# A change to a kernel

A Trainium2 kernel in Tile. Each change is traced through the code before it is run; then its result is given, and at the end why.

## The inputs

From the reference program:

~~~python
D_MODEL = 1024
BATCH = 1
SEQ = 256
DEPTH = 2
N_A_LAYERS = DEPTH // 2
N_B_LAYERS = DEPTH - N_A_LAYERS
MLSTM_HEADS = 4
MLSTM_INNER = 2 * D_MODEL
MLSTM_HEAD_DIM = MLSTM_INNER // MLSTM_HEADS
CONV_WIDTH = 4
MLSTM_CHUNK = 128
ATTN_HEADS = 16
ATTN_HEAD_DIM = D_MODEL // ATTN_HEADS
MOBA_BLOCK = 256
MOBA_TOPK = 3
MOBA_QCHUNK = 32
N_EXPERTS = 16
N_GROUPS = 4
EXPERTS_PER_GROUP = N_EXPERTS // N_GROUPS
MOE_TOPK = 2
D_FF_EXPERT = 512
MOE_ROW_BLOCK = 256
DEEPNORM_ALPHA = (2.0 * DEPTH) ** 0.25
DEEPNORM_BETA = (8.0 * DEPTH) ** -0.25
LN_EPS = 1e-5
N_MOD_PER_LAYER = 6
kernel_name = 'hybrid_mlstm_moba_groupmoe'
~~~

The reference program's inputs, by name, type and shape:

~~~text
x: float32 [1, 256, 1024]
c: float32 [1, 1024]
w_ada: float32 [1024, 14336]
b_ada: float32 [14336]
ln_g: float32 [2, 2, 1024]
ln_b: float32 [2, 2, 1024]
a_w_in: float32 [1, 1024, 4096]
a_conv_w: float32 [1, 4, 2048]
a_conv_b: float32 [1, 2048]
a_wq: float32 [1, 4, 512, 512]
a_wk: float32 [1, 4, 512, 512]
a_wv: float32 [1, 4, 512, 512]
a_w_if: float32 [1, 2048, 8]
a_b_if: float32 [1, 8]
a_gn_g: float32 [1, 2048]
a_skip: float32 [1, 2048]
a_w_out: float32 [1, 2048, 1024]
b_w_kv: float32 [1024, 2048]
b_wq: float32 [1, 1024, 1024]
b_wo: float32 [1, 1024, 1024]
moe_w_router: float32 [1024, 16]
moe_b_router: float32 [16]
moe_w_gate: float32 [2, 16, 1024, 512]
moe_w_up: float32 [2, 16, 1024, 512]
moe_w_down: float32 [2, 16, 512, 1024]
~~~

## The kernel

This version passes the check below. Parts that the changes do not touch are left out, as marked.

~~~python
from collections import deque
from contextlib import ExitStack
import numpy as np
import concourse.bass as bass
import concourse.tile as tile
from concourse import mybir
F32 = mybir.dt.float32
F32R = mybir.dt.float32r
BF16 = mybir.dt.bfloat16
I32 = mybir.dt.int32
AF = mybir.ActivationFunctionType
OP = mybir.AluOpType
AX = mybir.AxisListType
PSUM = bass.MemoryType.PSUM
P = 128
D = 1024
S = 256
NT = S // P
KD = D // P
DI = 2048
KI = DI // P
NH = 4
DH = DI // NH
AH = 16
E = 16
NG = 4
F = 512
SLOTS = 64
ALPHA = (2.0 * 2) ** 0.25
EPS = 1e-5
RING = 10
RING2 = 11
EXTRA = 4
RATE = (0.9, 1.2, 1.0)
ON_PE = (2, 4, 12, 6)
WA = 3
WB = 3
AHEAD = 100
FIRST = 300
POOL_LO = 1000
QZ = 3
LO_TAGS = ("yh", "yl", "aT", "shared")
SMALL = 1
FILL = 8, 2, 8
LEAD = 0, 0
PE_ORDER = 1, 0, 4, 3, 2
LAST = (0, 256), (256, 256), (512, 256), (768, 256)
PAST = 8
AT = 2, 6
BACC = dict(dynamic_dma_scratch_size=1024)
BIG = 1e30
def _columns(groups):
    at, span, o = {}, [], 0
    for g, names in enumerate(groups):
        o0 = o
        for n, w in names:
            at[n] = (g, o - o0, w)
            o += w
        span.append((o0, o - o0))
    return at, span, o
PC, PC_SPAN, NPC = _columns(((("c", KD), ("bada", 112), ("lng", 32), ("lnb", 32), ("wr", KD * E), ("br", E)),
                             (("cb", KI), ("gn", KI), ("skip", KI), ("cw", 4 * KI), ("wif", KI * 8), ("bif", 2))))
CS, CS_SPAN, NCS = _columns(((("ident", P), ("sel4", 1), ("iota", SLOTS), ("selr", E)),
                             (("hide", S), ("before", P), ("self", 12)), (("dist", 384),)))
def constants():
# ... lines 66 to 68 left out
    def put(name, v):
        g, o, w = CS[name]
        o += CS_SPAN[g][0]
        a[:, o:o + w] = v
# ... lines 73 to 78 left out
    put("iota", np.arange(SLOTS)[None, :])
    put("sel4", p % 32 == 0)
    m = np.zeros((P, 12))
    for g in range(4):
# ... lines 83 to 92 left out
class Blocks:
    def __init__(self, parts):
        self.parts = parts
    def __getitem__(self, key):
        p, k, n = key
        size = self.parts[0].shape[1]
        i, j = (k, k + 1) if isinstance(k, int) else (k.start, k.stop)
        assert (j - 1) // size == i // size
        return self.parts[i // size][p, i % size if isinstance(k, int) else slice(i % size, (j - 1) % size + 1), n]
def body(tc, **aps):
    with ExitStack() as ctx:
        _body(ctx, tc, **aps)
def _body(ctx, tc, x, w_ada, a_w_in, a_wq, a_wk, a_wv, a_w_out, b_w_kv, b_wq, b_wo, moe_w_gate, moe_w_up,
          moe_w_down, pc, rows, cst, out):
    nc = tc.nc
    V, A, G, T = nc.vector, nc.scalar, nc.gpsimd, nc.tensor
    keep = ctx.enter_context(tc.tile_pool(name="keep", bufs=1))
    small = ctx.enter_context(tc.tile_pool(name="small", bufs=2))
    ring = ctx.enter_context(tc.tile_pool(name="ring", bufs=RING * 2))
    psA = ctx.enter_context(tc.tile_pool(name="psA", bufs=4, space=PSUM))
    psB = ctx.enter_context(tc.tile_pool(name="psB", bufs=4, space=PSUM))
    def bankA(name):
        return psA.tile([P, 512], F32, tag="A", name=name)
    def bankB(name):
        return psB.tile([P, 512], F32, tag="B", name=name)
    cs = {0: keep.tile([P, CS_SPAN[0][1]], F32, name="cs")}
    pk = {0: keep.tile([P, PC_SPAN[0][1]], F32, name="pk")}
    xt = keep.tile([P, NT, D], F32, name="xt")
    rw = keep.tile([P, P], F32, name="rw")
    G.memset(rw, 0.0)
    nc.sync.dma_start(pk[0][:, 0:KD], pc[:, 0:KD])
    def load_x(q):
        nc.sync.dma_start(xt[:, :, 256 * q:256 * q + 256], x[:, 256 * q:256 * q + 256].rearrange("(t p) d -> p t d", p=P))
    def C(name):
        g, o, w = CS[name]
        return cs[g][:, o:o + w]
    def K(name):
        g, o, w = PC[name]
        return pk[g][:, o:o + w]
    def load_group(pool, tiles, spans, src, g, queue=A):
        o, w = spans[g]
        tiles[g] = pool.tile([P, w], F32, name=f"group{len(tiles)}_{w}")
        queue.dma_start(tiles[g], src[:, o:o + w])
    ident = C("ident")
    more, plan = deque(), deque()
    work = []
    count = [0]
    def piece(name, src):
        count[0] += 1
        src = src.rearrange("(k p) n -> p k n", p=P)
        _, k, n = src.shape
        m = min(1024 // n, k)
        parts = []
        for i in range(k // m):
            pool = ring
            if plan and plan[0]:
                pool = more[0]
                more.rotate(-1)
            plan.rotate(-1)
            parts.append(pool.tile([P, m, n], F32, tag="w", name=f"{name}_{i}"))
            nc.sync.dma_start(parts[i], src[:, m * i:m * i + m, :])
        return Blocks(parts)
    def more_rings(stack, n, name, lead, side=None):
        new = [stack.enter_context(tc.tile_pool(name=f"{name}{i}", bufs=1, side=side, reuse_waits="tile")) for i in range(n)]
        more.extendleft(new if side is None else new[::-1])
        make_plan(lead)
        def end():
            for p in new:
                more.remove(p)
            make_plan(0)
        stack.callback(end)
    def make_plan(lead):
        plan.clear()
        if more:
            lead = min(lead, len(more) - 1)
            n, m = 2 * RING + len(more) - lead, len(more) - lead
            plan.extend([1] * lead + [(i + 1) * m // n - i * m // n for i in range(n)])
    def room(name, n):
        return [ring.tile([P, 1024], F32, tag="w", name=f"{name}{i}") for i in range(n)]
    def cols(w, j, name):
        v = [piece(f"{name}_{i}", w[512 * i:512 * i + 512, 512 * j:512 * j + 512]) for i in range(2)]
        return lambda k: v[k // 4][:, k % 4:k % 4 + 2, :]
    turn = [0]
    def split(pool, src, name, dst=None):
        if dst is None:
            dst = pool.tile([P, 2, 2, 512], F32R, tag="whl", name=name)
        turn[0] += 1
        with tc.high_priority(AHEAD):
            A.copy(dst[:, 0], src)
            (G if turn[0] % POOL_LO == 0 else V).tensor_tensor(dst[:, 1], src, dst[:, 0].bitcast(F32), op=OP.subtract)
        return [(dst[:, 0, i, :], dst[:, 1, i, :]) for i in range(2)]
    def split_to(hi, lo, src):
        A.copy(hi, src)
        V.tensor_tensor(lo, src, hi.bitcast(F32), op=OP.subtract)
    def mm3(ps, l, r, start, stop):
        T.matmul(ps, l[0], r[0], start=start, stop=False, skip_group_check=True)
        T.matmul(ps, l[0], r[1], start=False, stop=False, skip_group_check=True)
        T.matmul(ps, l[1], r[0], start=False, stop=stop, skip_group_check=True)
    def dense_cm(pool, w, ks, act, banks, name, part=None):
        for i in range(0, len(ks), 2):
            if part is not None and i not in part:
                continue
            pump()
            ws = split(pool, w(ks[i]), f"{name}{ks[i]}")
            for z in range(2):
# ... lines 198 to 201 left out
                for c in range(4):
                    o = banks[c // 2][:, 256 * (c % 2):256 * (c % 2) + 256]
                    mm3(o, (hi[:, P * c:P * c + P], lo[:, P * c:P * c + P]), (h, l), i + z == 0 and c % 2 == 0, i + z == len(ks) - 1)
    def dense_tm(pool, w, ks, act, banks, name):
        for i in range(0, len(ks), 2):
            pump()
            ws = split(pool, w(ks[i]), f"{name}{ks[i]}")
            for z in range(2):
                if z:
                    pump()
                for t in range(NT):
                    mm3(banks[t], act(i + z, t), ws[z], i + z == 0, i + z == len(ks) - 1)
    mod = keep.tile([P, 14, KD], F32, name="mod")
    coef = keep.tile([P, 8, KD], F32, name="coef")
    csil = K("c")
    epsc = keep.tile([P, 1], F32, name="epsc")
    warm = keep.tile([P, 1], F32, name="warm")
    wr = keep.tile([P, KD * E + E], F32, name="wr")
    rb = keep.tile([P, 2 * E], F32, name="rb")
    G.memset(wr, 0.0)
    ones = keep.tile([P, 1], F32, name="ones")
# ... lines 223 to 227 left out
    before = keep.tile([P, P], BF16, name="before")
    onesq = keep.tile([P, 1], BF16, name="onesq")
    G.memset(onesq, 1.0)
    def shared(name):
        return keep.tile([P, 512], F32, tag="shared", name=name)
    def is_gate(j):
        return j < 12 and j % 3 == 2
    def ada_load(j, hf, i):
        return piece(f"ada{j}_{hf}_{i}", w_ada[512 * i:512 * i + 512, D * j + 512 * hf:D * j + 512 * hf + 512])
    def ada_sum(j, hf, red, accs):
        ps = bankB(f"adaps{j}_{hf}")
# ... lines 239 to 246 left out
        if not is_gate(j):
            mr = small.tile([P, 256], F32, tag="cv", name=f"mr{j}_{hf}")
# ... lines 249 to 258 left out
    def ada_columns(j, hf, mr):
        pt = bankB(f"adat{j}_{hf}")
        q = slice(64 * hf, 64 * hf + 64)
        for b in range(2):
            T.transpose(pt[:, 64 * b:64 * b + 64], mr[q, P * b:P * b + P], ident[q, q])
        k = 4 * hf
        V.tensor_tensor(mod[:, j, k:k + 4].rearrange("p (g b) -> p b g", b=2),
                        pt[:, 0:P].rearrange("p (b g z) -> p b g z", b=2, g=2)[:, :, :, 0],
                        K("bada")[:, 8 * j + k:8 * j + k + 4].rearrange("p (g b) -> p b g", b=2), op=OP.add)
    def ada_end(j, hf, red, accs, delay):
        mr = ada_sum(j, hf, red, accs)
        for _ in range(delay):
            yield 0
        if not is_gate(j):
            ada_columns(j, hf, mr)
    def ada_steps(j, hf, nacc=1, delay=8):
        acc = [work[0].tile([P, 512], F32, tag="adacc", name=f"adacc{j}_{hf}_{i}") for i in range(nacc)]
# ... lines 276 to 286 left out
        for _ in range(delay):
            yield 0
        yield from ada_end(j, hf, ones.to_broadcast([P, 32]), acc, delay // 4)
    def ada_pe(j, hf, delay=2):
        ps = bankB(f"adapp{j}_{hf}")
# ... lines 292 to 296 left out
        pr = work[0].tile([P, 512], F32, tag="adacc", name=f"adapr{j}_{hf}")
        A.copy(pr, ps)
        yield 8
        for _ in range(delay):
            yield 0
        yield from ada_end(j, hf, C("sel4").to_broadcast([P, 32]), [pr], delay)
    def run_all(g):
        for _ in g:
            pass
# ... lines 306 to 308 left out
    def step(g):
        try:
            return next(g)
        except StopIteration:
            return None
    def pump():
        for p in list(tail):
            if step(p[1]) is None:
                tail.remove(p)
        rate[1] = min(rate[1] + rate[0], 4.0)
        while todo and rate[1] >= 1:
            r = step(todo[0][1])
            if r:
                rate[1] -= r
            else:
                tail.append(todo.popleft())
    def ada_all(js=range(14)):
        for q in (tail, todo):
            for p in [p for p in q if p[0] in js]:
                run_all(p[1])
                q.remove(p)
    def queue(js, r):
        rate[0] = r
        todo.extend((j, (ada_pe if j in ON_PE else ada_steps)(j, hf)) for j in js for hf in range(2))
    def gate_rows(j):
        gt = keep.tile([P, D], F32, tag="gate", name=f"gate{j}")
        for h in range(2):
            pg = bankB(f"adag{j}_{h}")
            for g in range(2):
                q = 2 * h + g
                T.matmul(pg[:, 256 * g:256 * g + 256], ident[:, 32 * q:32 * q + 1].to_broadcast([P, P]), gaterow[j],
                         start=True, stop=True)
            A.activation(gt[:, 512 * h:512 * h + 512], pg, AF.Identity, bias=ones)
        return gt
    def coefs(i, ln, jsh, ks=slice(0, KD)):
        sc = coef[:, 2 * i, :]
        sh = coef[:, 2 * i + 1, :]
        V.tensor_scalar(sc[:, ks], mod[:, jsh + 1, ks], 1.0, None, op0=OP.add)
        if ln is None:
            V.tensor_copy(sh[:, ks], mod[:, jsh, ks])
        else:
            V.tensor_tensor(sh, sc, K("lnb")[:, 8 * ln:8 * ln + 8], op=OP.mult)
            V.tensor_tensor(sh, sh, mod[:, jsh, :], op=OP.add)
            V.tensor_tensor(sc, sc, K("lng")[:, 8 * ln:8 * ln + 8], op=OP.mult)
        return sc, sh
    def before_moe(layer):
        jm = 6 * layer + 3
        ada_all((jm - 1, jm, jm + 1))
        gate = gate_rows(jm - 1)
        sc, sh = coefs(1, 2 * layer, jm)
        wk = K("wr").rearrange("p (k e) -> p k e", e=E)
        t = small.tile([P, 2, KD, E], F32, tag="cv", name=f"wrt{layer}")
        for z, m in enumerate((sc, sh)):
            V.tensor_tensor(t[:, z], wk, m.unsqueeze(2).to_broadcast([P, KD, E]), op=OP.mult)
        ps = bankB(f"rb{layer}")
        T.matmul(ps[:, 0:2 * KD * E], ones.to_broadcast([P, P]), t.rearrange("p z k e -> p (z k e)"), start=True, stop=True)
        V.tensor_reduce(rb.rearrange("p (z e) -> p z e", z=2), ps[:, 0:2 * KD * E].rearrange("p (z k e) -> p z e k", z=2, k=KD),
                        axis=AX.X, op=OP.add)
        V.scalar_tensor_tensor(wr[:, 0:KD * E].rearrange("p (k e) -> p k e", e=E), rb[:, 0:E].unsqueeze(1).to_broadcast([P, KD, E]),
                               -1.0 / D, t[:, 0], op0=OP.mult, op1=OP.add)
        return gate
    def ln_rows(ln, t, scale):
        for q in range(2):
            for h in range(2):
                A.activation(t[q][:, 512 * h:512 * h + 512], ln_bank(ln, q, h, bankB), AF.Copy, scale=scale)
        return t
    def ln_bank(ln, q, h, bank):
        pg = bank(f"lnps{ln}_{q}_{h}")
        for z in range(4):
            r = 32 * q + 8 * ln + 4 * h + z
            T.matmul(pg[:, P * z:P * z + P], ident[:, r:r + 1].to_broadcast([P, P]), rw, start=True, stop=True)
        return pg
    def transposed(src, name, k2):
        pt = bankB(f"{name}{k2}")
        for kk in range(2):
            k = 2 * k2 + kk
            for t in range(NT):
                T.transpose(pt[:, 256 * kk + P * t:256 * kk + P * t + P], src[:, t, P * k:P * k + P], ident)
        return pt
    def modulated(src, emit, name):
        for k2 in range(KD // 2):
            pt = transposed(src, name, k2)
            for kk in range(2):
                emit(2 * k2 + kk, pt[:, 256 * kk:256 * kk + 256], k2 % 2)
    def affine(dst, ps, sc, sh, k, odd):
        if odd:
            V.tensor_scalar(dst, ps, sc[:, k:k + 1], sh[:, k:k + 1], op0=OP.mult, op1=OP.add)
        else:
            A.activation(dst, ps, AF.Identity, bias=sh[:, k:k + 1], scale=sc[:, k:k + 1])
    def affine_split(hi, lo, sc, sh, nm):
        def emit(k, ps, odd):
            t = small.tile([P, S], F32, tag="cv", name=f"{nm}{k}")
            affine(t, ps, sc, sh, k, odd)
            split_to(hi[:, k, :], lo[:, k, :], t)
        return emit
    def preload(func):
        ins = A.activation(warm, epsc, func)
        tc.keep_in_program_order(ins)
        return ins.ins
    def rstd_of(dst, var):
        A.activation(dst, var, AF.Sqrt, bias=epsc)
        V.reciprocal(dst, dst)
    def add_gated(t, o, n, y, gate, name, dst=xt):
        c = slice(o, o + n)
        tmp = small.tile([P, 512], F32, tag="lntmp", name=f"lntmp{name}{t}{o}")[:, 0:n]
        V.tensor_tensor(tmp, y, gate[:, c], op=OP.mult)
        V.tensor_tensor(dst[:, t, c], dst[:, t, c], tmp, op=OP.add)
    def ln_stats(src, t, name):
        st = small.tile([P, 4, 6], F32, tag="lnst", name=f"lnst{name}{t}")
        mv = small.tile([P, 2], F32, tag="lnmv", name=f"lnmv{name}{t}")
        rs = small.tile([P, 1], F32, tag="lnrs", name=f"lnrs{name}{t}")
        for i in range(4):
            V.bn_stats(st[:, i, :], src[:, t, 256 * i:256 * i + 256])
        V.bn_aggr(mv, st)
        rstd_of(rs, mv[:, 1:2])
        return mv[:, 0:1], rs
    def normalise(src, t, st, on_act=False):
        if on_act:
            nb = small.tile([P, 1], F32, tag="lnnb", name=f"lnnb{count[0]}_{t}")
            V.scalar_tensor_tensor(nb, st[0], -1.0, st[1], op0=OP.mult, op1=OP.mult)
            return A.activation(xt[:, t, :], src[:, t, :], AF.Identity, bias=nb, scale=st[1])
        return V.tensor_scalar(xt[:, t, :], src[:, t, :], st[0], st[1], op0=OP.subtract, op1=OP.mult)
    def ln_affine(row):
        for t in range(NT):
            G.tensor_tensor(xt[:, t, :], xt[:, t, :], row[0], op=OP.mult)
            G.tensor_tensor(xt[:, t, :], xt[:, t, :], row[1], op=OP.add)
    actx = ExitStack()
    wsp = actx.enter_context(tc.tile_pool(name="wsp", bufs=WA))
    work.append(actx.enter_context(tc.tile_pool(name="worka", bufs=2)))
    pa = actx.enter_context(tc.tile_pool(name="pa", bufs=1))
    pe = actx.enter_context(tc.tile_pool(name="pe", bufs=1))
    ph = pe.tile([P, KD, S], F32R, tag="hh", name="hh")
    xc, vall = {}, {}
    for n in PE_ORDER:
        if n == 4:
            pl_ = pe.tile([P, KD, S], F32R, name="hl")
        else:
            xc[n] = pe.tile([P, 4, S], F32, tag=f"xc{n}", name=f"xc{n}")
            vall[n] = pe.tile([P, NT, DH], F32, tag=f"v{n}", name=f"v{n}")
    ptx = ExitStack()
    pt1 = ptx.enter_context(tc.tile_pool(name="pt", bufs=1, side="right"))
    sT = pe.tile([P, NH, 384], F32, name="sT")
    wif = pe.tile([P, KI, 32], F32, name="wif")
# ... lines 452 to 455 left out
    def xm_dense(h, w, banks, part):
        dense_cm(wsp, w, range(KD), hact, banks, f"win{h}_", part)
    sc, sh = coef[:, 0, :], mod[:, 0, :]
    def stay_warm(n, name):
        ps = bankB(f"warm{name}")
        for _ in range(n):
            tc.keep_in_program_order(T.matmul(ps, onesq.to_broadcast([P, P]), onesq.to_broadcast([P, 512]), start=True, stop=True))
    stay_warm(FILL[0], 0)
    def start_ada(q):
        ps = bankB(f"adas{q}")
        pt = bankB(f"adat{q}")
        for m in (1, 0):
            w = piece(f"ada{m}_{q}", w_ada[:, D * m + 256 * q:D * m + 256 * q + 256])
            for k in range(KD):
                g = 32 * (k % 4)
                T.matmul(ps[g:g + 32, 256 * m:256 * m + 256], csil[:, k:k + 1].to_broadcast([P, 32]), w[:, k, :],
                         start=(k < 4), stop=(k >= 4), skip_group_check=True)
                if q == 0 and k % 4 == 3:
                    stay_warm(FILL[1], f"{m}{k}")
            if m and q == 0:
                nc.sync.dma_start(cs[0][:, 0:P + 1], cst[:, 0:P + 1])
                load_x(0)
                nc.sync.dma_start(pk[0][:, KD:], pc[:, KD:PC_SPAN[0][1]])
            elif m:
                load_x(q)
            with tc.high_priority(FIRST):
                start_mod(q, m, ps, pt)
        tx = transposed(xt, "tx", q)
        emit = affine_split(ph, pl_, sc, sh, "aff0_")
        if q == 0:
            stay_warm(FILL[2], "x")
        with tc.high_priority(FIRST):
            for kk in range(2):
                emit(2 * q + kk, tx[:, 256 * kk:256 * kk + 256], kk)
    def start_mod(q, m, ps, pt):
        pr = small.tile([P, S], F32, tag="cv", name=f"adapr{q}_{m}")
        A.copy(pr, ps[:, S * m:S * m + S])
        for b in range(2):
            T.matmul(pt[:, 2 * m + b:2 * m + b + 1], pr[:, P * b:P * b + P], C("sel4"), start=True, stop=True)
        k = slice(2 * q, 2 * q + 2)
        if m:
            V.scalar_tensor_tensor(sc[:, k], pt[:, 2:4], 1.0, K("bada")[:, KD + 2 * q:KD + 2 * q + 2], op0=OP.add, op1=OP.add)
        else:
            V.tensor_tensor(sh[:, k], pt[:, 0:2], K("bada")[:, k], op=OP.add)
    def start_loads(q):
        for h in range(3):
            win[h, 2 * q] = piece(f"win{h}_{q}", a_w_in[256 * q:256 * q + 256, 512 * h:512 * h + 512])[:, 0:2, :]
        if q == 1:
            load_group(pa, pk, PC_SPAN, pc, 1, nc.sync)
            G.tensor_copy(wif[:, :, 0:8], K("wif").rearrange("p (k j) -> p k j", j=8))
            nc.sync.dma_start(cs[0][:, P + 1:], cst[:, P + 1:CS_SPAN[0][1]])
            load_group(pa, cs, CS_SPAN, cst, 1, nc.sync)
            nc.sync.dma_start(rw[0:96, :], rows)
            G.tensor_copy(before, C("before"))
    def start_dense(q, hs=range(3)):
        for h in hs:
            xm_dense(h, lambda k: win[h, k], banks[h], range(2 * q, 2 * q + 2))
    start_ada(0)
    start_loads(0)
    for q in range(1, 4):
        start_ada(q)
        start_loads(q)
        start_dense(q - 1)
    for t in range(NT):
        G.tensor_scalar(xt[:, t, :], xt[:, t, :], ALPHA, 0.0, op0=OP.mult, op1=OP.add)
    def xm_part(h, banks=None):
        if banks is None:
            banks = [bankA(f"xm{h}_{i}") for i in range(2)]
            xm_dense(h, cols(a_w_in, h, f"win{h}"), banks, None)
        xm = pt1.tile([P, 4, 3 + S], F32, tag="xm", name=f"xm{h}")
        G.memset(xm[:, :, 0:3], 0.0)
        for i in range(2):
            A.copy(xm[:, 2 * i:2 * i + 2, 3:3 + S], banks[i].rearrange("p (a b) -> p a b", a=2))
        mh = pt1.tile([P, 4, S], F32R, tag="mh", name=f"mh{h}")
        ml = pt1.tile([P, 4, S], F32R, tag="ml", name=f"ml{h}")
        split_to(mh, ml, xm[:, :, 3:3 + S])
        cw = K("cw").rearrange("p (j k) -> p j k", j=4)
        cv = pa.tile([P, 4, S], F32, tag="q", name=f"cv{h}")
        for j in range(4):
            for c in range(4):
                n = 4 * h + c
                if j == 0:
                    A.activation(cv[:, c, :], xm[:, c, 0:S], AF.Identity, bias=K("cb")[:, n:n + 1], scale=cw[:, 0, n:n + 1])
                else:
                    V.scalar_tensor_tensor(cv[:, c, :], xm[:, c, j:j + S], cw[:, j, n:n + 1], cv[:, c, :], op0=OP.mult, op1=OP.add)
        A.activation(xc[h], cv, AF.Silu)
        ch = pa.tile([P, 4, S], F32R, tag="ch", name=f"ch{h}")
        cl = pt1.tile([P, 4, S], F32R, tag="cl", name=f"cl{h}")
        split_to(ch, cl, xc[h])
        return mh, ml, ch, cl
    def qkv_part(h, parts):
        mh, ml, ch, cl = parts
        wv, wq, wk = [(lambda v: lambda k: v[:, k:k + 2, :])(piece(f"w{n}{h}", w[h])) for n, w in (("v", a_wv), ("q", a_wq), ("k", a_wk))]
        banks = [bankA(f"v{h}_{t}") for t in range(NT)]
        dense_tm(wsp, wv, range(4), lambda k, t: (mh[:, k, P * t:P * t + P], ml[:, k, P * t:P * t + P]), banks, f"wv{h}_")
        for t in range(NT):
            A.copy(vall[h][:, t, :], banks[t])
        qT = pa.tile([P, 4, S], F32, tag="q", name=f"qT{h}")
        kT = pa.tile([P, 4, S], F32, tag="k", name=f"kT{h}")
        for nm, w, dst in (("q", wq, qT), ("k", wk, kT)):
            banks = [bankA(f"{nm}{h}_{i}") for i in range(2)]
            dense_cm(wsp, w, range(4), lambda k: (ch[:, k, :], cl[:, k, :]), banks, f"w{nm}{h}_")
            for i in range(2):
                pv = banks[i].rearrange("p (a b) -> p a b", a=2)
                A.copy(dst[:, 2 * i:2 * i + 2, :], pv)
        ps = bankB(f"sps{h}")
        for k in range(4):
# ... lines 563 to 566 left out
    def gates_part():
# ... lines 568 to 571 left out
        sif = pa.tile([P, S], F32, name="sif")
        V.tensor_copy(sif, pif[:, 0:S])
        pg2 = bankB("pgates")
        T.matmul(pg2[0:NH, 0:S], C("self")[:, 0:4], sif, start=True, stop=True)
        T.matmul(pg2[0:NH, S:2 * S], C("self")[:, 4:8], sif, start=True, stop=True)
        r1 = [small.tile([NH, 2, S], F32, tag="lntmp", name=f"grow{i}") for i in range(2)]
        gi, gf, ge, gu = [r1[i // 2][:, i % 2, :] for i in range(4)]
        gl, gd = [small.tile([NH, S], F32, tag="cv", name=f"growa{i}") for i in range(2)]
# ... lines 580 to 585 left out
        V.tensor_scalar(gu, ge, 1.0, None, op0=OP.add)
        A.activation(gl, gu, AF.Ln)
        V.tensor_scalar(gd, gu, -1.0, None, op0=OP.add)
        V.tensor_tensor(gd, ge, gd, op=OP.subtract)
        V.reciprocal(gu, gu)
        V.tensor_tensor(gd, gd, gu, op=OP.mult)
        V.tensor_tensor(gl, gl, gd, op=OP.add)
        V.scalar_tensor_tensor(gf, gf, 0.0, gl, op0=OP.min, op1=OP.subtract)
        G.memset(gz, 0.0)
        V.tensor_tensor_scan(gb, gf, gz, 0.0, op0=OP.add, op1=OP.add)
        V.tensor_tensor(gg, gi, gb, op=OP.subtract)
        gM = pa.tile([P, S], F32, name="gM")
# ... lines 598 to 600 left out
        A.activation(gm, gm, AF.Exp, scale=-1.0)
# ... lines 602 to 605 left out
        gcol = pa.tile([P, NT, 8], F32, name="gcol")
        V.tensor_copy(gcol, pcol[:, 0:16].rearrange("p (t j) -> p t j", t=2))
        return gM, gcol
    def decay_part(h, gM, gcol):
        hide = C("hide")
        pm = bankB(f"pm{h}")
        T.matmul(pm[:, 0:S], ident[:, h:h + 1].to_broadcast([P, P]), gM, start=True, stop=True)
        arg = small.tile([P, 384], F32, tag="lntmp", name=f"arg{h}")
        V.scalar_tensor_tensor(arg[:, 0:S], pm[:, 0:S], gcol[:, 0, h:h + 1], hide, op0=OP.subtract, op1=OP.max)
        V.scalar_tensor_tensor(arg[:, S:384], pm[:, P:S], gcol[:, 1, h:h + 1], hide[:, 0:P], op0=OP.subtract, op1=OP.max)
        A.activation(arg, arg, AF.Exp, scale=-1.0)
        V.tensor_tensor(sT[:, h, :], sT[:, h, :], arg, op=OP.mult)
    start_dense(3, range(1))
    parts = xm_part(0, banks[0])
    start_dense(3, range(1, 3))
    queue((2, 3, 4, 5, 12, 13, 6, 7), RATE[0])
    for h in range(1, NH):
        nxt = xm_part(h, banks[h] if h < 3 else None)
        qkv_part(h - 1, parts)
        parts = nxt
# ... lines 626 to 630 left out
    def z_dense(h, part):
        if h not in zs:
            zs[h] = cols(a_w_in, 4 + h, f"wz{h}"), [(bankA if h < 2 else bankB)(f"z{h}_{i}") for i in range(2)]
        dense_cm(wsp, zs[h][0], range(KD), hact, zs[h][1], f"wz{h}_", part)
    def z_out(h):
        sz = pa.tile([P, 4, S], F32, tag=("q", "k")[h % 2], name=f"sz{h}")
        for i in range(2):
            A.activation(sz[:, 2 * i:2 * i + 2, :], zs[h][1][i].rearrange("p (a b) -> p a b", a=2), AF.Silu)
        return sz
    def z_part(h):
        z_dense(h, range(KD))
        return z_out(h)
# ... lines 643 to 647 left out
    for h in range(NH):
        T.matmul(pd[32 * h:32 * h + 32, 0:S], ones.to_broadcast([P, 32]), sT[:, h, 0:S], start=True, stop=False)
        T.matmul(pd[32 * h:32 * h + 32, P:S], ones.to_broadcast([P, 32]), sT[:, h, S:384], start=False, stop=True)
    dr = small.tile([P, S], F32, tag="cv", name="denrow")
    A.copy(dr, pd[:, 0:S])
    pdt = bankB("pdt")
    for t in range(NT):
        T.transpose(pdt[:, P * t:P * t + P], dr[:, P * t:P * t + P], ident)
    den = pa.tile([P, NT, NH], F32, name="den")
    pdv = pdt[:, 0:S].rearrange("p (t h z) -> p t h z", t=NT, h=NH)[:, :, :, 0]
    V.scalar_tensor_tensor(den, pdv, -1.0, gcol[:, :, 4:8], op0=OP.mult, op1=OP.max)
    V.tensor_tensor(den, den, pdv, op=OP.max)
    V.reciprocal(den, den)
    den2 = pa.tile([P, NT, NH], F32, name="den2")
    V.tensor_tensor(den2, den, den, op=OP.mult)
    def num_part(h):
        nums = []
        for t in range(NT):
            pn = bankB(f"num{h}_{t}")
            src = [(0, sT[:, h, P * t:P * t + P])] + ([(1, sT[:, h, S:384])] if t else [])
            for i, (s_, l) in enumerate(src):
                T.matmul(pn, l, vall[h][:, s_, :], start=(i == 0), stop=(i == len(src) - 1))
            nums.append(pn)
        mv = small.tile([P, NT, 2], F32, tag="gnmv", name=f"gnmv{h}")
        for t in range(NT):
            st = small.tile([P, 6], F32, tag="gnst", name=f"gnst{h}_{t}")
            V.bn_stats(st, nums[t])
            V.bn_aggr(mv[:, t, :], st)
        sg = small.tile([P, NT], F32, tag="sg", name=f"sg{h}")
# ... lines 677 to 679 left out
        hn = pa.tile([P, NT, DH], F32, tag="ch", name=f"hn{h}")
        nb = small.tile([P, NT], F32, tag="gnnb", name=f"gnnb{h}")
# ... lines 682 to 685 left out
    def act_part(h, hn):
        hl = []
        def room_for():
            for n in ("v", "xc"):
                hl.append(pe.tile([P, 4, S], F32R, tag=f"{n}{h % 2}", name=f"a{n}{h}"))
        def split_half(c2):
            c = slice(2 * c2, 2 * c2 + 2)
            split_to(hl[0][:, c, :], hl[1][:, c, :], sz[h][:, c, :])
        if h >= 2:
            room_for()
        for c2 in range(2):
# ... lines 697 to 701 left out
            for c in range(2):
                n = 4 * h + 2 * c2 + c
                u = small.tile([P, S], F32, tag="cv", name=f"u{n}")
# ... lines 705 to 715 left out
    def wout_load(h):
        return [piece(f"wout{h}_{hf}", a_w_out[512 * h:512 * h + 512, 512 * hf:512 * hf + 512]) for hf in range(2)]
    def wout_part(h, w, ahl):
        ws = {}
        late = pe.tile([P, 2, 2, 512], F32R, tag="hh", name="wlate") if h == 3 else None
        for hf in range(2):
            for k in range(0, 4, 2):
                pump()
                pump()
                ws[k, hf], ws[k + 1, hf] = split(wsp, w[hf][:, k:k + 2, :], f"wo{h}_{k}{hf}", late if (k, hf) == (0, 0) else None)
            if h < 3:
                for t in range(NT):
# ... lines 728 to 750 left out
    def moe(layer, y, gate1, last):
        ln0 = 2 * layer
        jm = 6 * layer + 3
        with ExitStack() as mc:
            pm = mc.enter_context(tc.tile_pool(name=f"pm{layer}", bufs=1, reuse_waits="tile"))
            p2 = mc.enter_context(tc.tile_pool(name=f"pmd{layer}", bufs=2, reuse_waits="tile"))
# ... lines 757 to 759 left out
            xT = pm.tile([P, NT, KD, P], F32, tag="xe", name=f"xT{layer}")
            xh = pm.tile([P, NT, D], F32R, tag="acc", name=f"xh{layer}")
            xl = {(t, h): (keep if n == "shared" else pm).tile([P, 512], F32R, tag=n, name=f"xl{layer}_{t}{h}")
                  for (t, h), n in zip(((0, 0), (0, 1), (1, 0), (1, 1)), LO_TAGS)}
            lg = pm.tile([P, NT, E], F32, name=f"lg{layer}")
            for t in range(NT):
# ... lines 766 to 776 left out
                lr = small.tile([P, P], F32, tag="cv", name=f"lr{layer}_{t}")
# ... lines 778 to 784 left out
            def split_x(t):
                with tc.issue_after(end):
                    A.copy(xh[:, t, :], xt[:, t, :])
                for h in range(2):
                    c = slice(512 * h, 512 * h + 512)
                    G.tensor_tensor(xl[t, h], xt[:, t, c], xh[:, t, c].bitcast(F32), op=OP.subtract)
            split_x(0)
            def sm(nm, shape, dt=F32):
                return pm.tile([P] + shape, dt, name=f"{nm}_{layer}")
            def bc(t, n):
                return t.unsqueeze(len(t.shape)).to_broadcast(list(t.shape) + [n])
# ... lines 796 to 808 left out
            def losses(dst, s):
                for d, ge, lt in ((1, 0, 1), (2, 2, 2), (3, 1, 0)):
                    V.tensor_tensor(dst[:, :, d:4, ge], s[:, :, 0:4 - d], s[:, :, d:4], op=OP.is_ge)
                    V.tensor_tensor(dst[:, :, 0:4 - d, lt], s[:, :, 0:4 - d], s[:, :, d:4], op=OP.is_lt)
# ... lines 813 to 839 left out
            W = sm("W", [NT, E])
# ... lines 841 to 846 left out
            def onehot(q):
                oh = ohs[q] = pm.tile([P, NT, 4, SLOTS], F32R, tag="oh", name=f"onehot{layer}_{q}")
                for t in range(NT):
                    V.tensor_tensor(oh[:, t], bc(pos[:, t, 4 * q:4 * q + 4], SLOTS),
                                    C("iota").unsqueeze(1).to_broadcast([P, 4, SLOTS]), op=OP.is_equal)
# ... lines 852 to 860 left out
            def slots(t, e, n):
                return ohs[e // 4][:, t, e % 4:e % 4 + n, :].rearrange("p e s -> p (e s)")
            def gather(q):
                xe = pm.tile([P, KD, 256], F32, tag="xe", name=f"xe{layer}_{q}")
                for k2 in range(KD // 2):
                    if q:
                        hi = pm.tile([P, NT, S], F32R, tag=("yh", "aT")[k2 % 2], name=f"ghi{layer}_{q}{k2}")
                        lo = (small if k2 % 2 else pm).tile([P, NT, S], F32R, tag=("yl", "lntmp")[k2 % 2], name=f"glo{layer}_{q}{k2}")
# ... lines 869 to 886 left out
            def slots_T(b):
                pt = bankB(f"oT{layer}_{b}")
                for t in range(NT):
                    T.transpose(pt[:, P * t:P * t + P], slots(t, 2 * b, 2).bitcast(F32), ident)
                for t in range(NT):
                    T.matmul(pt[:, 256:256 + E], slots(t, 2 * b, 2).bitcast(F32), W[:, t, :], start=(t == 0), stop=(t == NT - 1))
                ohT[b] = p2.tile([P, S], F32R, tag="ohT", name=f"ohT{layer}_{b}")
                V.tensor_copy(ohT[b], pt[:, 0:S])
                for z in range(2):
                    V.tensor_copy(wsl[64 * z:64 * z + 64, b:b + 1], pt[64 * z:64 * z + 64, 256 + 2 * b + z:257 + 2 * b + z])
            def chunks(b):
                return ((0, 512), (512, 512)) if b < E // 2 - SMALL else LAST
# ... lines 899 to 905 left out
            def load(b, part, ahead=0):
                n = max(i for i, (c, p, _) in enumerate(order) if (c, p) == (b, part)) + 1 + ahead
                for c, p, i in order[len(ws):n]:
                    e, z = 2 * c + i % 2, i // 2
                    if p < 2:
                        src = (moe_w_gate, moe_w_up)[p][layer, e, 512 * z:512 * z + 512, :]
                    else:
                        o, w = chunks(c)[z]
                        src = moe_w_down[layer, e, :, o:o + w]
                    ws[c, p, i] = piece(f"w{layer}_{c}_{p}{i}", src)
            def gate_up(b, xe, p, name, between=None, bank=bankA):
                ps = bank(f"{name}{layer}_{b}")
                for k in range(KD):
                    if between and k == KD // 2:
                        between()
                    for z in range(2):
                        T.matmul(ps[64 * z:64 * z + 64, :], xe[:, k, P * (b % 2) + 64 * z:P * (b % 2) + 64 * z + 64],
                                 ws[b, p, 2 * (k // 4) + z][:, k % 4, :], start=(k == 0), stop=(k == KD - 1))
                return ps
            def gated(b, pg):
                a = shared(f"a{layer}_{b}")
                A.activation(a, pg, AF.Silu)
                return a
            def up_part(b, xe, a):
                pu = gate_up(b, xe, 1, "pu")
                V.tensor_tensor(a, a, pu, op=OP.mult)
            def transposed_a(b, a, tag="aT"):
                pt = bankB(f"aT{layer}_{b}")
                for k in range(4):
                    T.transpose(pt[:, P * k:P * k + P], a[:, P * k:P * k + P], ident)
                aT = pm.tile([P, 4, P], F32, tag=tag, name=f"aT{layer}_{b}")
                A.copy(aT, pt.rearrange("p (k s) -> p k s", k=4))
                return aT
            def down(b, h, py, aT):
                for k in range(4):
                    for z in range(2):
                        T.matmul(py[64 * z:64 * z + 64, :], aT[:, k, 64 * z:64 * z + 64], ws[b, 2, 2 * h + z][:, k, :],
                                 start=(k == 0), stop=(k == 3))
            def combine(b, h, y):
                o, w = chunks(b)[h]
                for t in range(NT):
                    po = bankB(f"po{layer}_{b}_{t}{h}")[:, 0:w]
                    oh = ohT[b][:, P * t:P * t + P]
                    if b == last_b:
                        T.matmul(po, oh.bitcast(F32), y, start=True, stop=True)
                        V.tensor_tensor(acc[:, t, o:o + w], acc[:, t, o:o + w], po, op=OP.add)
                    else:
                        for i in range(2):
                            T.matmul(po, oh, y[i], start=i == 0, stop=i == 1)
                        add_gated(t, o, w, po, gate, f"e{layer}_{b}_", acc)
            def outputs(b, h, py):
                o, w = chunks(b)[h]
                if b == last_b:
                    if not yg:
                        yg.append(pm.tile([P, D], F32, tag="xe", name=f"yg{layer}"))
                    y = yg[0][:, o:o + w]
                    V.scalar_tensor_tensor(y, py, wsl[:, b:b + 1], gate[:, o:o + w], op0=OP.mult, op1=OP.mult)
                    return y
                yh, yl = [pm.tile([P, w], F32R, tag=n, name=f"{n}{layer}_{b}_{h}") for n in ("yh", "yl")]
                A.activation(yh, py, AF.Copy, scale=wsl[:, b:b + 1])
                V.scalar_tensor_tensor(yl, py, wsl[:, b:b + 1], yh.bitcast(F32), op0=OP.mult, op1=OP.subtract)
                return yh, yl
            yg = []
            def down_part(*pairs):
                held = None
                for b, aT in pairs:
                    for h, (o, w) in enumerate(chunks(b)):
                        py = bankA(f"py{layer}_{b}_{h}")[:, 0:w]
                        down(b, h, py, aT)
                        if held:
                            combine(*held)
                        held = b, h, outputs(b, h, py)
                combine(*held)
            def overflow():
                with tc.tile_pool(name=f"ov{layer}", bufs=1) as po_:
# ... lines 981 to 984 left out
                    def next_w():
                        turn[0] += 1
                        return wts[turn[0] % 4]
# ... lines 988 to 994 left out
                    cnt = po_.tile([P, 1], F32, name=f"ocnt{layer}")
                    V.memset(cnt, 0.0)
                    with tc.For_i(0, E, 1) as e:
                        sel = po_.tile([P, E], F32, name=f"osel{layer}")
                        wc = po_.tile([P, NT], F32, name=f"owc{layer}")
                        V.tensor_scalar(sel, C("iota")[:, 0:E], cnt, None, op0=OP.is_equal)
                        V.tensor_scalar(cnt, cnt, 1.0, None, op0=OP.add)
                        for t in range(NT):
                            s2 = po_.tile([P, E], F32, name=f"os2{layer}_{t}")
                            V.tensor_tensor(s2, W2[:, t, :], sel, op=OP.mult)
                            V.tensor_reduce(wc[:, t:t + 1], s2, axis=AX.X, op=OP.add)
                        for t in range(NT):
# ... lines 1007 to 1021 left out
                            for h in range(2):
# ... lines 1023 to 1029 left out
                                tmp = small.tile([P, 512], F32, tag="lntmp", name=f"oy{layer}_{t}{h}")
# ... lines 1031 to 1036 left out
            acc = pm.tile([P, NT, D], F32, tag="acc", name=f"acc{layer}")
# ... lines 1038 to 1043 left out
            def rest():
                n = nc.values_load(mxi[0:1, 0:1], min_val=0, max_val=S)
                with tc.If(n > SLOTS):
                    overflow()
# ... lines 1048 to 1085 left out
    wsp = bctx.enter_context(tc.tile_pool(name="wspb", bufs=WB, reuse_waits="tile"))
    pbh = bctx.enter_context(tc.tile_pool(name="pbh", bufs=1, reuse_waits="tile"))
    pb3 = bctx.enter_context(tc.tile_pool(name="pb3", bufs=3, reuse_waits="tile"))
    work[0] = bctx.enter_context(tc.tile_pool(name="workb", bufs=2, reuse_waits="tile"))
    pb = bctx.enter_context(tc.tile_pool(name="pb", bufs=1, reuse_waits="tile"))
    qh = pb.tile([P, KD, S], F32R, name="qh")
    ql = pb.tile([P, KD, S], F32R, name="ql")
    kh = pb.tile([P, KD, S], F32R, name="kh")
    kl = pb.tile([P, KD, S], F32R, name="kl")
# ... lines 1095 to 1097 left out
    kT = pbh.tile([P, KD, S], F32, tag="kT", name="bkT")
    vv = pbh.tile([P, NT, D], F32, tag="vv", name="bv")
    qzs = [pb.tile([P, 2, 2, S], F32, name=f"qz{i}") for i in range(QZ)]
# ... lines 1101 to 1105 left out
    def k_part(i):
        w = cols(b_w_kv, i, f"wk_{i}")
        banks = [bankA(f"bk{i}_{c}") for c in range(2)]
        dense_cm(wsp, w, range(KD), lambda k: (kh[:, k, :], kl[:, k, :]), banks, f"bk{i}_")
        for c in range(2):
            A.copy(kT[:, 4 * i + 2 * c:4 * i + 2 * c + 2, :], banks[c].rearrange("p (a b) -> p a b", a=2))
    def v_part(i):
        w = cols(b_w_kv, 2 + i, f"wv_{i}")
        banks = [bankA(f"bv{i}_{t}") for t in range(NT)]
        dense_tm(wsp, w, range(KD), lambda k, t: (kh[:, k, P * t:P * t + P], kl[:, k, P * t:P * t + P]), banks, f"bv{i}_")
        for t in range(NT):
            A.copy(vv[:, t, 512 * i:512 * i + 512], banks[t])
    def q_part(i):
        w = cols(b_wq, i, f"wq_{i}")
        banks = [bankA(f"bq{i}_{c}") for c in range(2)]
        dense_cm(wsp, w, range(KD), lambda k: (qh[:, k, :], ql[:, k, :]), banks, f"bq{i}_")
        for c2 in range(2):
            pv = banks[c2].rearrange("p (a b) -> p a b", a=2)
            qz = qzs[(2 * i + c2) % QZ]
            V.tensor_scalar(qz[0:64, 0], pv[0:64], 0.125, None, op0=OP.mult)
            V.tensor_scalar(qz[64:128, 1], pv[64:128], 0.125, None, op0=OP.mult)
    def scores(e):
        qz = qzs[(e // 2) % QZ]
        sb = pb3.tile([P, 2, 384], F32, tag="sb", name=f"sb{e}")
# ... lines 1130 to 1135 left out
        mx = small.tile([P, NT, 2], F32, tag="mx", name=f"mx{e}")
        sm_ = small.tile([P, NT, 2], F32, tag="smx", name=f"smx{e}")
# ... lines 1138 to 1146 left out
    def attend(e, sb):
        po = bankA(f"bo{e}")
        for par in range(2):
# ... lines 1150 to 1153 left out
            pT = work[0].tile([P, 384], F32, tag="pT", name=f"bpT{h}")
# ... lines 1155 to 1163 left out
    lnrow = pbh.tile([P, 2, D], F32, tag="oh", name="lnrow")
    ln_affine(ln_rows(1, [lnrow[:, q, :] for q in range(2)], ALPHA))
    oh_ = pbh.tile([P, KD, S], F32R, tag="oh", name="oh_")
    ol_ = pbh.tile([P, KD, S], F32R, name="ol_")
# ... lines 1168 to 1191 left out
    def wo_mm(t, hf, k, wp):
        mm3(yB[t][hf], (oh_[:, k, P * t:P * t + P], ol_[:, k, P * t:P * t + P]), wp, k == 0, k == KD - 1)
# ... lines 1194 to 1201 left out
    late = [pbh.tile([P, 2, 2, 512], F32R, tag=n, name=f"{n}_wo") for n in ("kT", "vv")]
# ... lines 1203 to 1215 left out
_BIG = ['x', 'w_ada', 'a_w_in', 'a_wq', 'a_wk', 'a_wv', 'a_w_out', 'b_w_kv', 'b_wq', 'b_wo', 'moe_w_gate', 'moe_w_up',
        'moe_w_down']
_OUT = (S, D)
# ... lines 1219 to 1235 left out
def kernel(**inputs):
# ... lines 1237 to 1241 left out
    for n, a in arr.items():
        feeds[f"in_{n}_dram"] = a
        args[n] = nc.dram_tensor(f"in_{n}_dram", a.shape, mybir.dt.from_np(a.dtype), kind="ExternalInput").ap()
    args["out"] = nc.dram_tensor("out_0_dram", _OUT, F32, kind="ExternalOutput").ap()
# ... lines 1246 to 1250 left out
~~~

## The check

Each version is built for the chip and then run in the instruction-level simulator with its race detector on. The run must end, and the outputs must be finite and agree with the reference within bounds. A version can fail by a data race, a semaphore race, a deadlock, NaN or inf, wrong values, a read of memory that it has not written, or a refusal by the build. The simulator fills memory that was never written with NaN and refuses most reads of bytes that still belong to an earlier tile. Tile gives a tile its slot at its first write; tiles of one tag take their slots in the order in which the code first writes them, while other ready work may be reordered; a deadlock over slots is found when the kernel is built.

## Change 1, to the kernel above

~~~diff
--- before.py
+++ after.py
@@ -1,5 +1,6 @@
 from collections import deque
 from contextlib import ExitStack
+from types import SimpleNamespace
 import numpy as np
 import concourse.bass as bass
 import concourse.tile as tile
@@ -41,6 +42,9 @@
 QZ = 3
 LO_TAGS = ("yh", "yl", "aT", "shared")
 SMALL = 1
+PIN = True
+START = dict(p=(1, "P"), P=(0, "P"), v=(1, "V"), V=(0, "V"), g=(1, "G"), G=(0, "G"))
+SEQ = "vdd1xPd0", "vdd1xPd0", "vdd1xPd0"
 FILL = 8, 2, 8
 LEAD = 0, 0
 PE_ORDER = 1, 0, 4, 3, 2
@@ -105,7 +109,14 @@
 def _body(ctx, tc, x, w_ada, a_w_in, a_wq, a_wk, a_wv, a_w_out, b_w_kv, b_wq, b_wo, moe_w_gate, moe_w_up,
           moe_w_down, pc, rows, cst, out):
     nc = tc.nc
-    V, A, G, T = nc.vector, nc.scalar, nc.gpsimd, nc.tensor
+    V, A, G = nc.vector, nc.scalar, nc.gpsimd
+    pinned = [False]
+    def ordered(f):
+        def g(*a, **kw):
+            ins = f(*a, **kw)
+            return tc.keep_in_program_order(ins) if pinned[0] else ins
+        return g
+    T = SimpleNamespace(matmul=ordered(nc.tensor.matmul), transpose=ordered(nc.tensor.transpose))
     keep = ctx.enter_context(tc.tile_pool(name="keep", bufs=1))
     small = ctx.enter_context(tc.tile_pool(name="small", bufs=2))
     ring = ctx.enter_context(tc.tile_pool(name="ring", bufs=RING * 2))
@@ -461,25 +472,53 @@
         for _ in range(n):
             tc.keep_in_program_order(T.matmul(ps, onesq.to_broadcast([P, P]), onesq.to_broadcast([P, 512]), start=True, stop=True))
     stay_warm(FILL[0], 0)
-    def start_ada(q):
-        ps = bankB(f"adas{q}")
-        pt = bankB(f"adat{q}")
+    def start_ada_load(q):
         for m in (1, 0):
-            w = piece(f"ada{m}_{q}", w_ada[:, D * m + 256 * q:D * m + 256 * q + 256])
-            for k in range(KD):
-                g = 32 * (k % 4)
-                T.matmul(ps[g:g + 32, 256 * m:256 * m + 256], csil[:, k:k + 1].to_broadcast([P, 32]), w[:, k, :],
-                         start=(k < 4), stop=(k >= 4), skip_group_check=True)
-                if q == 0 and k % 4 == 3:
-                    stay_warm(FILL[1], f"{m}{k}")
+            wada[m, q] = piece(f"ada{m}_{q}", w_ada[:, D * m + 256 * q:D * m + 256 * q + 256])
             if m and q == 0:
                 nc.sync.dma_start(cs[0][:, 0:P + 1], cst[:, 0:P + 1])
                 load_x(0)
                 nc.sync.dma_start(pk[0][:, KD:], pc[:, KD:PC_SPAN[0][1]])
             elif m:
                 load_x(q)
+    def start_sum(q, m, eng):
+        w = wada[m, q]
+        if eng == "P":
+            ps = bankB(f"adas{m}_{q}")
+            acc = [work[0].tile([P, 256], F32, tag="adacc", name=f"adacs{m}_{q}")]
+            for k in range(KD):
+                g = 32 * (k % 4)
+                T.matmul(ps[g:g + 32, 0:256], csil[:, k:k + 1].to_broadcast([P, 32]), w[:, k, :],
+                         start=(k < 4), stop=(k >= 4), skip_group_check=True)
+                if q == 0 and k % 4 == 3:
+                    stay_warm(FILL[1], f"{m}{k}")
             with tc.high_priority(FIRST):
-                start_mod(q, m, ps, pt)
+                A.copy(acc[0], ps[:, 0:256])
+        else:
+            e = V if eng == "V" else G
+            two = work[0].tile([P, 2, 256], F32, tag="adacc", name=f"adacs{m}_{q}")
+            acc = [two[:, 0], two[:, 1]]
+            with tc.high_priority(FIRST):
+                for k in range(KD):
+                    a, c = acc[k % 2], csil[:, k:k + 1]
+                    if k < 2:
+                        e.tensor_scalar(a, w[:, k, :], c, 0.0, op0=OP.mult, op1=OP.add)
+                    else:
+                        e.scalar_tensor_tensor(a, w[:, k, :], c, a, op0=OP.mult, op1=OP.add)
+        sums[m, q] = acc, C("sel4") if eng == "P" else ones
+    def start_mod(q, m):
+        acc, red = sums[m, q]
+        pt = bankB(f"adat{m}_{q}")
+        with tc.high_priority(FIRST):
+            for b in range(2):
+                for i, a in enumerate(acc):
+                    T.matmul(pt[:, b:b + 1], a[:, P * b:P * b + P], red, start=(i == 0), stop=(i == len(acc) - 1))
+            k = slice(2 * q, 2 * q + 2)
+            if m:
+                V.scalar_tensor_tensor(sc[:, k], pt[:, 0:2], 1.0, K("bada")[:, KD + 2 * q:KD + 2 * q + 2], op0=OP.add, op1=OP.add)
+            else:
+                V.tensor_tensor(sh[:, k], pt[:, 0:2], K("bada")[:, k], op=OP.add)
+    def start_emit(q):
         tx = transposed(xt, "tx", q)
         emit = affine_split(ph, pl_, sc, sh, "aff0_")
         if q == 0:
@@ -487,16 +526,6 @@
         with tc.high_priority(FIRST):
             for kk in range(2):
                 emit(2 * q + kk, tx[:, 256 * kk:256 * kk + 256], kk)
-    def start_mod(q, m, ps, pt):
-        pr = small.tile([P, S], F32, tag="cv", name=f"adapr{q}_{m}")
-        A.copy(pr, ps[:, S * m:S * m + S])
-        for b in range(2):
-            T.matmul(pt[:, 2 * m + b:2 * m + b + 1], pr[:, P * b:P * b + P], C("sel4"), start=True, stop=True)
-        k = slice(2 * q, 2 * q + 2)
-        if m:
-            V.scalar_tensor_tensor(sc[:, k], pt[:, 2:4], 1.0, K("bada")[:, KD + 2 * q:KD + 2 * q + 2], op0=OP.add, op1=OP.add)
-        else:
-            V.tensor_tensor(sh[:, k], pt[:, 0:2], K("bada")[:, k], op=OP.add)
     def start_loads(q):
         for h in range(3):
             win[h, 2 * q] = piece(f"win{h}_{q}", a_w_in[256 * q:256 * q + 256, 512 * h:512 * h + 512])[:, 0:2, :]
@@ -510,12 +539,32 @@
     def start_dense(q, hs=range(3)):
         for h in hs:
             xm_dense(h, lambda k: win[h, k], banks[h], range(2 * q, 2 * q + 2))
-    start_ada(0)
+            yield
+    wada, sums = {}, {}
+    start_ada_load(0)
     start_loads(0)
+    pinned[0] = PIN
+    for m in (1, 0):
+        start_sum(0, m, "P")
+        start_mod(0, m)
+    start_emit(0)
     for q in range(1, 4):
-        start_ada(q)
+        start_ada_load(q)
         start_loads(q)
-        start_dense(q - 1)
+        dense = start_dense(q - 1)
+        for i, op in enumerate(SEQ[q - 1]):
+            if op == "d":
+                next(dense)
+            elif op == "x":
+                start_emit(q)
+            elif op in "01":
+                start_mod(q, int(op))
+            else:
+                m, eng = START[op]
+                start_sum(q, m, eng)
+        for _ in dense:
+            pass
+    pinned[0] = False
     for t in range(NT):
         G.tensor_scalar(xt[:, t, :], xt[:, t, :], ALPHA, 0.0, op0=OP.mult, op1=OP.add)
     def xm_part(h, banks=None):
@@ -615,9 +664,11 @@
         V.scalar_tensor_tensor(arg[:, S:384], pm[:, P:S], gcol[:, 1, h:h + 1], hide[:, 0:P], op0=OP.subtract, op1=OP.max)
         A.activation(arg, arg, AF.Exp, scale=-1.0)
         V.tensor_tensor(sT[:, h, :], sT[:, h, :], arg, op=OP.mult)
-    start_dense(3, range(1))
+    for _ in start_dense(3, range(1)):
+        pass
     parts = xm_part(0, banks[0])
-    start_dense(3, range(1, 3))
+    for _ in start_dense(3, range(1, 3)):
+        pass
     queue((2, 3, 4, 5, 12, 13, 6, 7), RATE[0])
     for h in range(1, NH):
         nxt = xm_part(h, banks[h] if h < 3 else None)
~~~

### Trace

1. The hunks, in the diff's order.
 - Import and constants: `SimpleNamespace`, `PIN`, `START`, and `SEQ` with the string `"vdd1xPd0"` three times.
 - `T` becomes a namespace whose `matmul` and `transpose` pass through `ordered`, which pins TensorE instructions while `pinned[0]` is true.
 - `start_ada` splits into `start_ada_load` (ring tiles, tag "w"), `start_sum` (tag "adacc" in `work[0]`, a B bank only for "P"), `start_mod` (one B bank `adat{m}_{q}`, writes `sc` or `sh`) and `start_emit` (B bank `tx`, reads `sc`, `sh`, writes `ph`, `pl_`).
 - The old `start_mod` goes, with its "cv" tile `adapr`.
 - `start_dense` becomes a generator. The driver runs quarter 0 straight and quarters 1 to 3 by `SEQ`. The two later calls of `start_dense(3, ...)` are drained by loops.

2. Generators. Does every dense part still run? For q=1, `dense = start_dense(0)`. Each of the three "d" letters advances it to one yield, so heads 0, 1 and 2 are issued. The closing `for _ in dense: pass` ends it. q=2 drains `start_dense(1)` and q=3 drains `start_dense(2)`. For quarter 3, `for _ in start_dense(3, range(1))` and its partner over `range(1, 3)` give all three heads. The lambda reads `win[h, k]` inside `dense_cm` before the yield, so `h` is the right one. All twelve parts are issued.

3. Ring order. Do the loads still find slots? A `w_ada` piece has k=8 and n=256, so m=4 and two tiles; three `win` pieces add one tile each. That is 7 per quarter, 28 in all, on 20 slots (`plan` is taken as empty here). Tile 20, the last of q=2, reuses tile 0, whose readers are in `start_sum(0, 1, "P")`. Tiles 21 to 27 can take the slots of 1 to 7: the rest of quarter 0, freed by the sums and `start_dense(0)`, and the first of quarter 1, freed by its "v". All of these readers are issued before the q=3 loads, and none needs a q=3 tile, so no cycle forms.

4. PE sum for quarter 0. Trip k=0: g=0, `start=True` into partitions 0 to 31. Trip k=3: g=96, start. Trip k=4: g=0 again, no start, stop. Trip k=7: g=96, stop. Does a start in one group clear another's bits? The PSUM page of the Trainium skill puts the cleared region at one bank by the quadrants written, and each group has its own quadrant. The bank is now separate for each m, so m=0 cannot disturb m=1. `A.copy(acc[0], ps[:, 0:256])` reads what the eight matmuls wrote.

5. The Vector sum. For q=1 "v" gives (1, "V"). Trip k=0 writes `acc[0]` by `tensor_scalar`, k=1 writes `acc[1]`, and k=2 reads and writes `acc[0]`, in the order the code traces. k=7 closes `acc[1]`. Both halves are written before being read. The operands are SBUF tiles with a `[P, 1]` pointer scalar, legal on VectorE. "adacc" here holds 2*256 = 512 columns, no larger than the `[P, 512]` tile already under that tag.

6. `start_mod` reduction. For "V", each column b has two matmuls, i=0 with start and i=1 with stop. Does the start of b=1 harm b=0? It clears bits, not data, and column 0 has already received both matmuls, pinned in that order. For "P" one matmul with `C("sel4")` takes one row of each 32, and the four rows add up the eight k. `cs[0][:, 0:P + 1]` holds `ident` and `sel4` and is loaded in `start_ada_load(0)`. `ones` has its memset among left-out lines. The arithmetic agrees with the old result.

7. B banks and the pinned order. Lines 452 to 455, which set up `banks`, are left out, so the number of free B slots cannot be stated. The order for q=1 is `adat1_1`, `tx1`, `adas0_1`, then `adat0_1`, with head 2's first write possibly between. Each of these rotating banks is released by a Vector or Scalar read of its own that needs no later TensorE instruction, provided the readers in `start_emit` wait on nothing later; step 8 settles that. `stay_warm` wraps an already pinned matmul a second time during q=0. What `keep_in_program_order` returns is not visible, so this stays a small build risk.

8. Who writes the operands of `start_emit(q)`? Quarter 0 first: the loop `for m in (1, 0)` runs `start_mod` twice, then `start_emit(0)`. Columns 0 and 1 of `sc` and `sh` exist. Now q=1 by hand through `"vdd1xPd0"`:
 - "v": `start_sum(1, 1, "V")`.
 - "d", "d": heads 0 and 1 of quarter 0.
 - "1": `start_mod(1, 1)` writes `sc[:, 2:4]`.
 - "x": `start_emit(1)` calls `emit(2, ...)` and `emit(3, ...)`.
 - "P": `start_sum(1, 0, "P")`.
 - "d": head 2.
 - "0": `start_mod(1, 0)` writes `sh[:, 2:4]`.

 `emit` calls `affine`, which for k=2 runs `A.activation(dst, ps, AF.Identity, bias=sh[:, k:k + 1], ...)` and for k=3 runs a Vector `tensor_scalar` with `sh[:, k:k + 1]`. Both read `sh` columns 2 and 3 before the only printed write of them, at "0".

9. Could the scheduler swap them? Tile follows the order in which accesses are traced. The read at "x" comes first, so the later write waits for the read. `high_priority(FIRST)` surrounds both and cannot turn a read-then-write into a write-then-read. This also confirms step 7: `tx` is released without waiting for "0", so the mistake makes no cycle.

10. What do those bytes hold? `sh = mod[:, 0, :]`, and `mod` is a `keep` tile with one buffer, which no earlier tile owned. `start_mod(0, 0)` has given it its slot by writing columns 0 and 1. Columns 2 to 7 of row j=0 have no earlier writer: `queue` takes js from 2 up, and comes later. Lines 223 to 227 are left out; a memset of `mod` there would make the result finite but lacking the shift. No printed line fills it, so the bytes are the simulator's NaN.

11. Propagation. The bias is added to every element, so all of `t` is NaN. `split_to(hi[:, k, :], lo[:, k, :], t)` puts NaN in `ph` and `pl_` for k=2 and 3, and the quarter-1 dense matmuls during q=2 spread it into the input projection. q=2 (columns 4, 5) and q=3 (columns 6, 7) repeat the same order. No later line rewrites `ph` from a valid shift.

12. Forecast. The early read of `sh` is certain on every schedule and is met at q=1. The cause is an unwritten shift, and because the simulator supplies NaN for unwritten bytes, it should show as NaN in the affine result. A direct report of the unwritten read is the near alternative. The doubled pin is only a possible build fault, and the ring and bank orders show none.

Verdict before the run: it produces NaN or inf (chance of passing: 4 in 100).

### Result

The version read memory that it had not written, or went out of bounds.

~~~text
RuntimeError: Attempt to read data for sbuf tensor mod_76 (id: 10) accessed memory that's uninitialized
~~~

## Trying a fix

Step 8 found this fault. The message's `mod_76` (id 10) is very likely the tile `mod`, whose row 0 is `sh`. It names no column. In all three `SEQ` strings, "0" has to come before "x".

~~~diff
--- before.py
+++ after.py
@@ -45,5 +45,5 @@
 PIN = True
 START = dict(p=(1, "P"), P=(0, "P"), v=(1, "V"), V=(0, "V"), g=(1, "G"), G=(0, "G"))
-SEQ = "vdd1xPd0", "vdd1xPd0", "vdd1xPd0"
+SEQ = "vdd1Pd0x", "vdd1Pd0x", "vdd1Pd0x"
 FILL = 8, 2, 8
 LEAD = 0, 0
~~~

With "1" and "0" both ahead of "x", each `emit` finds its two columns of `sc` and `sh` written, and the next quarter's dense part still comes after it. The new B order is `adat1`, `adas0`, `adat0`, `tx`; each bank is read out without later TensorE work, so no cycle is expected. The failing run had already been built, which speaks for the double pin. The left-out set-up of `banks` and of `ones` remains a small risk. Chance of passing: 88 in 100.

The patched version passed the check.

The run confirms that the new order builds and gives right values; it was not run on a chip. The patch cures the fault: both writes now precede `emit` in all three quarters. It gives up the early place of the transposes, ahead of "P" and head 2, though `transposed` reads neither `sc` nor `sh`; `start_emit` is the other place to mend. The try guessed at the left-out set-up of `banks` and `ones`, and said so.

## Why change 1 failed

The rule comes from the message: the simulator refuses most reads of SBUF bytes that nothing has written, this read of `mod` among them. Tile orders accesses as they are traced, so a write traced after the read cannot supply it. In the kernel before the change, `start_ada` called `start_mod` for m=1 and m=0 before it built `emit`, which protected the same reads.

A chip would be harmed, by the code alone: the affine would add whatever the bytes held instead of the shift, for columns 2 to 7, with nothing to correct it later (not run).

The trace in hindsight. The cause was right, but the outcome came one stage earlier than forecast. Step 8 decided it, with steps 9 and 10 confirming order and missing writer.

False: step 12, "it should show as NaN in the affine result"; the read of `mod` itself was refused, the course step 12 kept as "near alternative". Step 11's spread of NaN was therefore never reached.

Recounted and correct: 7 ring tiles per quarter, 28 in all on 20 slots; `sh` columns 2 and 3 at q=1.

Left-out lines: `banks` in step 7, and 223 to 227 in step 10. The message settles that nothing there filled all the columns read. The failing run reached the simulator, so step 7's double pin did not stop the build; the patched version keeps that double pin and passed. It also builds with its own order of B banks, in which `tx` follows `adat0`.

To carry over. When one routine is split into pieces driven by an order string, run the string by hand for each trip and check that every column a consumer reads, here both scale and shift, has its producer traced before it.
